# A change to a kernel

A Trainium2 kernel in raw Bass. Each change is traced through the code before it is run; then its result is given, and at the end why.

## The inputs

From the reference program:

~~~python
D_MODEL = 1024
BATCH = 1
SEQ = 512
DEPTH = 1
DEC_BATCH = 8
DEC_SEQ = 4
PAST_LEN = 4096
PAGE_SIZE = 128
MIX_WIDTH = D_MODEL
POOL_WIDTH = MIX_WIDTH // 2
POOL_WINDOWS = (2, 4, 8, 16)
POOL_GROUPS = len(POOL_WINDOWS)
POOL_GROUP_DIM = POOL_WIDTH // POOL_GROUPS
POOL_BUF = max(POOL_WINDOWS) - 1
SGU_WIDTH = MIX_WIDTH - POOL_WIDTH
SGU_HEADS = 4
SGU_HEAD_DIM = SGU_WIDTH // SGU_HEADS
CHUNK = 128
IN_WIDTH = POOL_WIDTH + 2 * SGU_WIDTH
N_EXPERTS = 32
TOP_K = 4
D_FF = D_MODEL
SWIGLU_LIMIT = 7.0
SWIGLU_ALPHA = 1.702
MOE_BLOCK = 128
PLE_DIM = 256
RMS_EPS = 1e-6
LN_EPS = 1e-5
kernel_name = "hybrid_pool_sgu_moe_decoder_step"
_drawn_inputs = setup_inputs
def setup_inputs(seed: int = 0) -> dict:
    key = jax.random.key(seed)
    ks = jax.random.split(key, 32)
    f32 = jnp.float32
    nrm = lambda k, shape, scale: jax.random.normal(k, shape, f32) * scale
    return {
        "x_prompt": nrm(ks[0], (BATCH, SEQ, D_MODEL), 1.0),
        "x_sample": nrm(ks[1], (DEC_BATCH, DEC_SEQ, D_MODEL), 1.0),
        "state_pool": nrm(ks[2], (DEPTH, DEC_BATCH, POOL_BUF, POOL_WIDTH), 1.0),
        "p_prompt": nrm(ks[3], (DEPTH, BATCH, SEQ, PLE_DIM), 1.0),
        "p_sample": nrm(ks[4], (DEPTH, DEC_BATCH, DEC_SEQ, PLE_DIM), 1.0),
        "norm_mix": 1.0 + nrm(ks[5], (DEPTH, D_MODEL), 0.01),
        "w_in": nrm(ks[6], (DEPTH, D_MODEL, IN_WIDTH), D_MODEL ** -0.5),
        "w_pool": nrm(ks[7], (DEPTH, POOL_GROUPS, POOL_GROUP_DIM, POOL_GROUP_DIM), POOL_GROUP_DIM ** -0.5),
        "pool_scale": 1.0 + nrm(ks[8], (DEPTH, POOL_GROUPS, POOL_GROUP_DIM), 0.1),
        "sgu_ln_g": 1.0 + nrm(ks[9], (DEPTH, SGU_HEADS, SGU_HEAD_DIM), 0.01),
        "sgu_ln_b": nrm(ks[10], (DEPTH, SGU_HEADS, SGU_HEAD_DIM), 0.01),
        "sgu_w": nrm(ks[11], (DEPTH, SGU_HEADS, CHUNK, CHUNK), CHUNK ** -0.5),
        "sgu_b": 1.0 + nrm(ks[12], (DEPTH, SGU_HEADS, CHUNK), 0.1),
        "w_out": nrm(ks[13], (DEPTH, MIX_WIDTH, D_MODEL), MIX_WIDTH ** -0.5),
        "norm_ffn": 1.0 + nrm(ks[14], (DEPTH, D_MODEL), 0.01),
        "w_router": nrm(ks[15], (DEPTH, D_MODEL, N_EXPERTS), D_MODEL ** -0.5),
        "b_router": nrm(ks[16], (DEPTH, N_EXPERTS), 0.01),
        "w_up": nrm(ks[17], (DEPTH, N_EXPERTS, D_MODEL, 2 * D_FF), D_MODEL ** -0.5),
        "b_up": nrm(ks[18], (DEPTH, N_EXPERTS, 2 * D_FF), 0.01),
        "w_down": nrm(ks[19], (DEPTH, N_EXPERTS, D_FF, D_MODEL), D_FF ** -0.5),
        "b_down": nrm(ks[20], (DEPTH, N_EXPERTS, D_MODEL), 0.01),
        "w_ple_gate": nrm(ks[21], (DEPTH, D_MODEL, D_MODEL), D_MODEL ** -0.5),
        "w_ple_proj": nrm(ks[22], (DEPTH, PLE_DIM, D_MODEL), PLE_DIM ** -0.5),
        "norm_final": 1.0 + nrm(ks[23], (D_MODEL,), 0.01),
    }
def setup_inputs(seed=0):
    import zlib
    import numpy as np
    out = dict(_drawn_inputs(seed))
    spreads = {}
    factors = {'sgu_ln_g': 19.588,
     'sgu_ln_b': 65.024,
     'b_up': 8.0,
     'b_down': 59.875,
     'norm_final': 194.799,
     'norm_mix': 2.748,
     'norm_ffn': 10.959,
     'b_router': 8.0}
    for name, (base, spread) in spreads.items():
        noise = np.random.default_rng([zlib.crc32(name.encode()), seed]).standard_normal(out[name].shape)
        drawn = base * np.exp(spread * noise) if base else spread * noise
        out[name] = __import__('jax').numpy.asarray(drawn.astype(out[name].dtype))
    for name, factor in factors.items():
        out[name] = (out[name] * factor).astype(out[name].dtype)
    return out
~~~

## The kernel

This version passes the check below. Parts that the changes do not touch are left out, as marked.

~~~python
from contextlib import ExitStack
import concourse.bass as bass
from concourse import mybir
F32 = mybir.dt.float32
F32R = mybir.dt.float32r
I32 = mybir.dt.int32
U32 = mybir.dt.uint32
ALU = mybir.AluOpType
ACT = mybir.ActivationFunctionType
AX = mybir.AxisListType
P = 128
RING = 6
SPLIT = 3
UP_CHUNKS = 8
DN_CHUNKS = 4
STEP_CHUNKS = UP_CHUNKS + DN_CHUNKS
FIRST_GATHER = 7
NO_ROW = 4096
def build(nc, x_prompt, x_sample, state_pool, p_prompt, p_sample, norm_mix, w_in, w_pool, pool_scale,
# ... lines 20 to 22 left out
    SEQ, D = x_prompt.shape[1:]
    DB, DS = x_sample.shape[:2]
    NS = DB * DS
    T = SEQ + NS
    TT = SEQ // P + 1
    LAST = TT - 1
    NT = [P] * LAST + [NS]
# ... lines 30 to 33 left out
    KD = D // P
    IN = w_in.shape[2]
    SG = (IN - PW) // 2
    E = w_router.shape[2]
    FF = w_down.shape[2]
    TOPK = 4
    PD = w_ple_proj.shape[1]
    KP = PD // P
    OVER = T * TOPK // P - 1
    NBLK = E + OVER + 2
    LEAD = 16
    SB = LEAD + DS
    EXT = LEAD + SEQ + DB * SB
    NORM_EPS, LN_EPS = 1e-6, 1e-5
    LIMIT, ALPHA = 7.0, 1.702
    xn_dram = nc.dram_tensor("xn_rows", [T, D], F32, kind="Internal").ap()
# ... lines 50 to 53 left out
    with ctx:
        def sb(name, shape, dt=F32, scope=ctx):
            return scope.enter_context(nc.sbuf_tensor(name, shape, dt))
        def sem(name):
            return ctx.enter_context(nc.semaphore(name))
        ident = sb("ident", [P, P])
        resid = sb("resid", [P, TT, D])
        topw = sb("topw", [P, TT, TOPK])
        code_of = sb("code_of", [P, NBLK], U32)
        token_of = sb("token_of", [P, NBLK], U32)
# ... lines 64 to 67 left out
        over_pos = sb("over_pos", [P, TT, TOPK])
        over_block = sb("over_block", [P, TT, TOPK])
        slot_iota = sb("slot_iota", [P, P])
        block_iota = sb("block_iota", [P, NBLK])
        block_expert = sb("block_expert", [P, NBLK])
        block_expert_i = sb("block_expert_i", [P, NBLK], I32)
        over_i = sb("over_i", [P, 1], I32)
        cur_expert = sb("cur_expert", [P, 1])
        bias_row = sb("bias_row", [P, 1])
        half_neg = sb("half_neg", [P, 16])
        with ExitStack() as s:
# ... lines 79 to 95 stand in the diff
            w_u_sb = sb("w_u_sb", [P, KD, SG], scope=s)
        with ExitStack() as s:
# ... lines 98 to 100 left out
        with ExitStack() as s:
            w_out_b = sb("w_out_b", [P, KD // 2, D], scope=s)
# ... lines 103 to 112 stand in the diff
                w_z_hi1 = sb("w_z_hi1", [P, KD // 2, PW], F32R, scope=s2)
            uT = sb("uT", [P, G, T], scope=s)
            gain = sb("gain", [P, D], scope=s)
            gain2 = sb("gain2", [P, D], scope=s)
            xn = sb("xn", [P, 2, D], scope=s)
# ... lines 118 to 121 left out
            with ExitStack() as s2:
                v_sb = sb("v_sb", [P, TT, SG], scope=s2)
                sumA = sb("sumA", [P, EXT], scope=s2)
# ... lines 125 to 133 stand in the diff
                sgu_w_sb = sb("sgu_w_sb", [P, G, P], scope=s2)
                wsT = sb("wsT", [P, G, P], scope=s2)
                sgu_bias = sb("sgu_bias", [P, G, P], scope=s2)
            rank = sb("rank", [P, TT, E], scope=s)
            sb("unused", [P, 2 * TT * E], scope=s)
            over_cmp = sb("over_cmp", [P, OVER + 2, E], scope=s)
            chosen = sb("chosen", [P, TT, TOPK, E], scope=s)
# ... lines 141 to 167 left out
            before = sb("before", [P, P], scope=s)
# ... lines 169 to 173 left out
            exps = sb("exps", [P, TT, TOPK], scope=s)
            exp_sum = sb("exp_sum", [P, TT], scope=s)
            exp_rcp = sb("exp_rcp", [P, TT], scope=s)
# ... lines 177 to 179 left out
            count = sb("count", [P, E], scope=s)
            over = sb("over", [P, E], scope=s)
# ... lines 182 to 184 left out
        with ExitStack() as s:
# ... lines 186 to 194 left out
            route_tmp = sb("route_tmp", [P, TT, TOPK, E], scope=s)
# ... lines 196 to 208 stand in the diff
            sq3 = sb("sq3", [P, TT], scope=s)
# ... lines 210 to 213 left out
        HT = T // 2
# ... lines 215 to 221 stand in the diff
        assert TT == 5
        JOBS = [(name, "A" if name[0] in ("xT", "v") else "V") for name in START]
        JOBS += [(("z", g), "A") for g in range(G)] + [(("newpool", 0), "A")]
        for g in range(G):
            JOBS += [(("u", g), "A"), (("pool", g), "V"), (("gating", g), "V")]
# ... lines 227 to 243 stand in the diff
            EMPTIED[name] = sum(w == who for _, w in JOBS[:n + 1])
        TOTAL = {who: sum(w == who for _, w in JOBS) for who in "AV"}
        s_job = sem("job_filled")
        s_emptied = {"A": sem("job_emptied_act"), "V": sem("job_emptied_dve")}
        def bank(name, b=0):
            return ps[:, 2 * (JOB[name] % 4) + b, :]
        def banks(name):
            n = 2 * (JOB[name] % 4)
            return ps[:, n:n + 2, :]
        def job_free(pe, name):
            n = JOB[name]
            if n >= 4:
                old, who = JOBS[n - 4]
                pe.wait_ge(s_emptied[who], EMPTIED[old])
        def job_filled(eng, name):
            eng.wait_ge(s_job, JOB[name] + 1)
        ld = {n: sem("ld_" + n) for n in (
            "gain w_v w_z w_u small pool_w state sgu ln w_out gain2 router bias ple p gain_f w_out2 w_out3".split())}
# ... lines 262 to 268 left out
        s_xn = sem("xn_ready")
# ... lines 270 to 280 left out
        s_xrow = [sem(f"xn_rows_stored_{t}") for t in range(TT)]
        s_top = sem("tops")
        s_exp = sem("exps")
        s_mask = sem("masks")
        s_route = sem("routing_ready")
        s_bias_hi = sem("bias_hi")
        s_bias = sem("bias_table")
# ... lines 288 to 290 left out
        s_lo = sem("chunk_lo")
# ... lines 292 to 298 stand in the diff
        s_xtp = sem("x_transposed")
        s_xhi = sem("xT_hi_ready")
        s_xlo = sem("xT_lo_ready")
        s_oh = sem("bias_picks_ready")
# ... lines 303 to 318 left out
        s_yk = [[sem(f"expert_rows_landed_{i}_{h}") for h in range(2)] for i in range(YB)]
# ... lines 320 to 324 left out
        s_glo = sem("gate_weights_lo")
# ... lines 326 to 334 left out
        gu = ps[:, 0:4, :].rearrange("p a b -> p (a b)")
        dn = ps[:, 4:6, :].rearrange("p a b -> p (a b)")
# ... lines 337 to 342 stand in the diff
            if not (isinstance(J, int) and STEP_CHUNKS * J + s < SPLIT):
# ... lines 344 to 356 left out
        def gate_hi_products(pe, t):
            pe.wait_ge(s_x2h, t + 1)
            pe.wait_ge(s_ghi, DN_CHUNKS)
# ... lines 360 to 365 stand in the diff
                    pe.matmul(ps[:, 2 * (t % 2) + b, :], x2T_hi[:, t % 2, k, :], gate_hi[k // 2][:, k % 2, cols],
# ... lines 367 to 379 left out
        def _(sp):
            def load(dst, src, name):
                sp.dma_start(dst, src).then_inc(ld[name], 16)
# ... lines 383 to 436 left out
            for c in range(RING - 2, RING):
# ... lines 438 to 451 stand in the diff
                step(J, J + 1, J)
            sp.wait_ge(s_route, 1)
            n_over = sp.value_load(over_i[0:1, 0:1], min_val=0, max_val=OVER)
# ... lines 455 to 465 left out
            for c in range(DN_CHUNKS):
# ... lines 467 to 483 stand in the diff
                sp.dma_start(dst, out_rows[0:NT[t], t % 2, :]).then_inc(s_ost[t % 2], 16)
            sp.wait_ge(s_ost[0], 16 * ((TT + 1) // 2))
# ... lines 486 to 488 left out
        def _(pool):
            chain = [0]
            def link(ins):
                chain[0] += 1
                ins.then_inc(s_pchain, 1)
                pool.wait_ge(s_pchain, chain[0])
# ... lines 495 to 560 left out
            pool.wait_ge(s_job, JOB[("u", G - 1)] + 1)
# ... lines 562 to 569 stand in the diff
# ... lines 570 to 611 left out
        def _(act):
# ... lines 613 to 666 left out
            act.dma_start(new_sgu_v.rearrange("a b s c -> (a b s) c"), v_sb[0:NS, LAST, :]).then_inc(s_out, 16)
            act.wait_ge(s_mix, 2 * G)
# ... lines 669 to 704 stand in the diff
                act.activation(h2T[:, t % 2, :, :], banks(("h2T", t)).rearrange("p a (b n) -> p (a b) n", n=P),
                               ACT.Copy).then_inc(s_emptied["A"], 1)
# ... lines 707 to 712 left out
            for t in range(TT):
                act.wait_ge(s_xrow[t], 16)
# ... lines 715 to 728 stand in the diff
# ... lines 729 to 739 left out
            def step(J, first=False):
# ... lines 741 to 748 left out
# ... lines 749 to 755 stand in the diff
# ... lines 756 to 780 left out
# ... lines 781 to 787 stand in the diff
# ... lines 788 to 794 left out
        def _(pe):
# ... lines 796 to 872 left out
            for g in range(G):
# ... lines 874 to 885 left out
                pe.matmul(bank(name, 1)[:, 0:NS], v_sb[0:NS, LAST, g * P:(g + 1) * P], block_w[0:NS, g, :],
                          start=True, stop=True).then_inc(s_job, 1)
# ... lines 888 to 903 stand in the diff
                    n = NT[i]
                    job_free(pe, name)
                    for ks in w_z_halves:
                        for b in range(2):
                            for k in range(ks.start, ks.stop):
# ... lines 909 to 916 left out
# ... lines 917 to 934 stand in the diff
                if 0 <= i - 2 < TT:
# ... lines 936 to 938 left out
                    pe.wait_ge(s_emptied["A"], EMPTIED[("h2T", t)])
                    pe.matmul(bank(name)[:, 0:E], ones[0:1, :], b_router_sb[:], start=True, stop=False)
# ... lines 941 to 947 stand in the diff
# ... lines 948 to 956 left out
            for t in range(TT):
                mm = pe.matmul(bank(name)[:, 0:E], ones[:], mask[:, t, :], start=(t == 0), stop=(t == LAST))
            mm.then_inc(s_job, 1)
            name = ("slots", 0)
            job_free(pe, name)
# ... lines 962 to 985 stand in the diff
                    pe.wait_ge(s_alo, u - 1)
                elif u == 1:
                    pe.wait_ge(s_xlo, 1)
                for k in range(KD):
                    mm = pe.transpose(tp[:, k * P:(k + 1) * P], x_rows[:, k * P:(k + 1) * P], ident[:])
                mm.then_inc(s_xtp, 1)
            def a_transposes(u):
                pe.wait_ge(s_act, u + 1)
                pe.wait_ge(s_xlo, u + 2)
# ... lines 995 to 1011 stand in the diff
                for k, (xh, xl, base, width) in enumerate(parts):
                    for c in range(0, width, 512):
                        mm = pe.matmul(out[:, c:c + 512], xh, w_lo[:, s % SPLIT, base + c:base + c + 512],
                                       start=False, stop=last and k == len(parts) - 1, skip_group_check=True)
                mm.then_inc(s_lused, 1)
            def up_start(u):
                pe.wait_ge(s_xhi, u + 1)
                pe.wait_ge(s_xlo, u + 1)
                pe.wait_ge(s_oh, u + 1)
# ... lines 1021 to 1027 stand in the diff
                return dn, [(aT_hi[:, 2 * c + j, :], aT_lo[:, 2 * c + j, :], j * D, D) for j in range(2)]
            def up_hi(J, s, c):
                hi_products(J, s, *up_args(c))
# ... lines 1031 to 1046 stand in the diff
                    up_hi(J, UP_CHUNKS + c, c)
# ... lines 1048 to 1053 left out
                for c in range(DN_CHUNKS):
# ... lines 1055 to 1057 left out
                    if c > 0:
                        dn_lo(J, 2 * UP_CHUNKS + c - 1, c - 1)
# ... lines 1060 to 1080 stand in the diff
                step(J)
            n_over = pe.value_load(over_i[0:1, 0:1], min_val=0, max_val=OVER)
# ... lines 1083 to 1085 left out
                        step(b + (E - 1))
# ... lines 1087 to 1098 stand in the diff
                if t >= 2:
# ... lines 1100 to 1111 left out
        def _(dve):
            chain = [0]
            def link(ins):
                chain[0] += 1
                ins.then_inc(s_chain, 1)
                dve.wait_ge(s_chain, chain[0])
# ... lines 1118 to 1196 left out
            dve.tensor_copy(scaleT[:], bank(name, 1)[:, G * n:G * n + G]).then_inc(s_emptied["V"], 1)
# ... lines 1198 to 1233 left out
                dve.tensor_copy(logits[:, t, :], bank(name)[:, 0:E]).then_inc(s_emptied["V"], 1)
# ... lines 1235 to 1247 left out
            for i in range(TT + 2):
# ... lines 1249 to 1257 left out
                if i < TT:
# ... lines 1259 to 1261 left out
                    if i >= 2:
                        job_filled(dve, ("h2T", i - 2))
                        dve.wait_ge(s_xrow[i - 2], 16)
                    dve.scalar_tensor_tensor(out=xn[:, i % 2, :], in0=resid[:, i, :], scalar=rstd2[:, i:i + 1], in1=gain2[:],
# ... lines 1266 to 1273 stand in the diff
                dve.tensor_tensor(w_lo[:, s % SPLIT, :], raw[:, s % RING, :], w_hi[:, s % SPLIT, :].bitcast(F32),
                                  ALU.subtract).then_inc(s_lo, 1)
# ... lines 1276 to 1278 left out
            def by_choice(a):
                return a.rearrange("p t (k o) -> p t k o", o=1)
# ... lines 1281 to 1287 stand in the diff
            dve.tensor_tensor(route_tmp[:], chosen[:], per_expert(bank(name)[:, 0:TT * E].rearrange("p (t e) -> p t e", e=E)),
                              ALU.mult).then_inc(s_emptied["V"], 1)
# ... lines 1290 to 1297 stand in the diff
            dve.tensor_copy(count[:], bank(name)[:, 0:E]).then_inc(s_emptied["V"], 1)
            dve.wait_ge(s_emptied["V"], EMPTIED[name])
            dve.tensor_scalar(over_depth[:], pos[:], float(2 * P), None, ALU.is_ge)
            link(dve.tensor_scalar(over[:], count[:], float(P + 1), None, ALU.is_ge))
            job_filled(dve, ("slots", 0))
# ... lines 1303 to 1308 stand in the diff
                                             op0=ALU.is_ge, op1=ALU.add)
# ... lines 1310 to 1320 left out
            link(dve.tensor_tensor(over_rows[:],
                                   block_iota[:, 0:OVER + 2].rearrange("p (o a b) -> p o a b", o=1, a=1).to_broadcast(
                                       [P, TT, TOPK, OVER + 2]),
# ... lines 1324 to 1334 stand in the diff
                moe["n"] += 1
                ins.then_inc(s_chain, 1)
                dve.wait_ge(s_chain, moe["base"] + moe["n"])
# ... lines 1338 to 1341 left out
            def stage(J):
                dve.wait_ge(s_gather, 16 * J + 48)
# ... lines 1344 to 1351 stand in the diff
                dve.wait_ge(s_xhi, u + 1)
# ... lines 1353 to 1362 left out
            def activation(u):
                dve.wait_ge(s_gs, u + 1)
                dve.wait_ge(s_lin, u + 1)
                dve.scalar_tensor_tensor(out=lin[:], in0=lin[:], scalar=1.0, in1=glu[:], op0=ALU.add,
                                         op1=ALU.mult).then_inc(s_act, 1)
# ... lines 1368 to 1388 left out
                                   ALU.is_le))
# ... lines 1390 to 1412 stand in the diff
            moe["base"] = before_steps + LINKS
# ... lines 1414 to 1418 left out
            with dve.If(n_over > 0):
                with dve.Fori(0, OVER) as b:
                    with dve.If(b < n_over):
# ... lines 1422 to 1431 stand in the diff
            for c in range(DN_CHUNKS):
# ... lines 1433 to 1438 stand in the diff
                tail[0] += 1
                ins.then_inc(s_tchain, 1)
                dve.wait_ge(s_tchain, tail[0])
# ... lines 1442 to 1449 stand in the diff
                    ins = dve.scalar_tensor_tensor(out=x, in0=yk[:, k, :], scalar=topw[0:n, t, k:k + 1], in1=x,
# ... lines 1451 to 1486 left out
def kernel(**inputs):
# ... lines 1488 to 1493 left out
    for name in _INS:
        a = _np.ascontiguousarray(inputs[name])
        arrays[f"in_{name}_dram"] = a
        args.append(nc.dram_tensor(f"in_{name}_dram", a.shape, _mybir.dt.from_np(a.dtype), kind="ExternalInput").ap())
    for i, shape in enumerate(_OUTS):
        args.append(nc.dram_tensor(f"out_{i}_dram", shape, _mybir.dt.from_np(_np.dtype("float32")), kind="ExternalOutput").ap())
# ... lines 1500 to 1502 left out
~~~

## The check

Each version is built for the chip and then run in the instruction-level simulator with its race detector on. The run must end, and the outputs must be finite and agree with the reference within bounds. A version can fail by a data race, a semaphore race, a deadlock, NaN or inf, wrong values, a read of memory that it has not written, or a refusal by the build. The simulator fills memory that was never written with NaN and refuses most reads of bytes that still belong to an earlier tile.

## Change 1, to the kernel above

~~~diff
--- before.py
+++ after.py
@@ -79,17 +79,28 @@
             xTh = sb("xTh", [P, KD, T], F32R, scope=s)
         with ExitStack() as s:
             bias_hl = sb("bias_hl", [P, 2 * FF + D], F32R, scope=s)
-        gate_hi3 = sb("gate_hi3", [P, 2, D], F32R)
-        junk_t = sb("junk_t", [P, D])
+        with ExitStack() as s:
+            gate_hi3 = sb("gate_hi3", [P, 2, D], F32R, scope=s)
+        sb("bias_hl_up", [P, 2 * FF])
+        with ExitStack() as s:
+            junk_t = sb("junk_t", [P, D], scope=s)
+        sb("bias_hl_dn", [P, D])
+        with ExitStack() as s:
+            gain_f = sb("gain_f", [P, D], scope=s)
         x_rows = sb("x_rows", [P, D])
-        picks = sb("picks", [P, 2, TT, P])
+        gates = sb("gates", [P, TT, 4, E])
         with ExitStack() as s:
             xT = sb("xT", [P, KD, TT * P], scope=s)
         with ExitStack() as s:
             xTl = sb("xTl", [P, KD, TT * P], F32R, scope=s)
         with ExitStack() as s:
             bias_raw = sb("bias_raw", [P, 2 * FF + D], scope=s)
-        ple = sb("ple", [P, TT, D])
+        with ExitStack() as s:
+            gate = sb("gate", [P, 2, D], scope=s)
+        w_proj_sb = sb("w_proj_sb", [P, KP, D])
+        p_sb = sb("p_sb", [P, TT, PD])
+        pT = sb("pT", [P, KP, T])
+        gatesT = sb("gatesT", [P, T], F32R)
         with ExitStack() as s:
             w_v_sb = sb("w_v_sb", [P, KD, SG], scope=s)
             w_z_sb = sb("w_z_sb", [P, KD, PW], scope=s)
@@ -103,10 +114,10 @@
             w_out_a = sb("w_out_a", [P, KD // 2, D], scope=s)
         with ExitStack() as s:
             raw = sb("raw", [P, RING, 2 * FF], scope=s)
-        sb("raw_0_1", [P, 2, 2 * FF])
-        x2T_hi = sb("x2T_hi", [P, 2, KD, P], F32R)
-        x2T_lo = sb("x2T_lo", [P, 2, KD, P], F32R)
-        sb("raw_4_5", [P, 2, 2 * FF])
+        with ExitStack() as s:
+            gate_lo = sb("gate_lo", [P, KD, D], F32R, scope=s)
+        sb("raw_slots", [P, 4, 2 * FF])
+        yk0 = sb("raw_4_5", [P, TOPK, D])
         with ExitStack() as s:
             ext = sb("ext", [P, G, EXT], scope=s)
             with ExitStack() as s2:
@@ -125,9 +136,8 @@
                 sumB = sb("sumB", [P, EXT], scope=s2)
                 diff = sb("diff", [P, T], scope=s2)
                 gated = sb("gated", [P, T], scope=s2)
-            w_proj_sb = sb("w_proj_sb", [P, KP, D], scope=s)
-            pT = sb("pT", [P, KP, T], scope=s)
-            p_sb = sb("p_sb", [P, TT, PD], scope=s)
+            picks = sb("picks", [P, TOPK, TT, P], scope=s)
+            sb("v_and_sums", [P, KP * D + TT * PD + KP * T - TOPK * TT * P], scope=s)
             chosen_row = sb("chosen_row", [P, TT, TOPK, E], scope=s)
             with ExitStack() as s2:
                 w_pool_sb = sb("w_pool_sb", [P, G, P], scope=s2)
@@ -196,13 +206,14 @@
             over_rows = sb("over_rows", [P, TT, TOPK, OVER + 2], scope=s)
             sb("rest_of_ln", [P, FF - TT * TOPK * (E + OVER + 2)], scope=s)
             oh_up = sb("oh_up", [P, P], F32R, scope=s)
-            oh_dn = sb("oh_dn", [P, P], F32R, scope=s)
-        with ExitStack() as s:
-            gate_lo = sb("gate_lo", [P, KD, D], F32R, scope=s)
-            gate = sb("gate", [P, 2, D], scope=s)
+            sb("unused_picks", [P, P], scope=s)
+        with ExitStack() as s:
+            ple = sb("ple", [P, TT, D], scope=s)
+            yk1 = sb("yk1", [P, TOPK, D], scope=s)
+            x2T_hi = sb("x2T_hi", [P, 2, KD, P], F32R, scope=s)
+            x2T_lo = sb("x2T_lo", [P, 2, KD, P], F32R, scope=s)
             out_rows = sb("out_rows", [P, 2, D], scope=s)
-            gain_f = sb("gain_f", [P, D], scope=s)
-            sb("aT_and_y_rows", [P, 3, D], scope=s)
+            sb("y_rows_kept", [P, D], scope=s)
             gate_hi = [sb(f"gate_hi{i}", [P, 2, D], F32R, scope=s) for i in range(2)]
             sb("bias_picks", [P, 2, P], scope=s)
             gate_hi += [sb("gate_hi2", [P, 2, D], F32R, scope=s), gate_hi3]
@@ -215,7 +226,7 @@
         assert SEQ > HT
         STORES = 3 + DB
         YB = 2
-        YK_SLOT = (4, 0)
+        YK = (yk0, yk1)
         ps = ctx.enter_context(nc.psum_tensor("ps", [P, 8, 512], F32))
         START = [("xT", 0), ("v", 0), ("xT", 1), ("xT", 2), ("v", 1), ("xT", 3), ("xT", 4), ("v", 2), ("misc", 0), ("v", 3),
                  ("blockw", 0), ("v", 4)]
@@ -227,17 +238,13 @@
         for t in range(TT + 2):
             if t < TT:
                 JOBS.append((("out", t), "V"))
-            if t == LAST:
-                JOBS += [(("pT", i), "A") for i in range(TT)]
-            if t == TT:
-                JOBS.append((("ple", 0), "A"))
             if 0 <= t - 1 < TT:
                 JOBS.append((("h2T", t - 1), "A"))
             if 0 <= t - 2 < TT:
                 JOBS.append((("logits", t - 2), "V"))
-        JOBS += [(("ple", 1), "A"), (("rank", 0), "V"), (("count", 0), "V"), (("slots", 0), "V")] + [(("ple", t), "A") for t in range(2, LAST)]
-        JOBS += [(("over", 0), "V"), (("ple", LAST), "A")]
-        assert TT == 5 and all(n % 4 != 3 for n in range(len(JOBS) - 2, len(JOBS)))
+        JOBS += [(("pT", i), "A") for i in range(TT)]
+        JOBS += [(("rank", 0), "V"), (("count", 0), "V"), (("slots", 0), "V"), (("gatesT", 0), "V")]
+        assert TT == 5 and (len(JOBS) - 1) % 4 != 3
         JOB = {name: n for n, (name, _) in enumerate(JOBS)}
         EMPTIED = {}
         for n, (name, who) in enumerate(JOBS):
@@ -292,7 +299,13 @@
         s_hused = sem("chunk_hi_used")
         s_lused = sem("chunk_lo_used")
         s_picks = sem("picks_ready")
-        s_picked = sem("picks_used")
+        s_overps = sem("over_slots_summed")
+        s_gates = sem("gates_ready")
+        s_gthi = sem("gatesT_hi")
+        s_bdp = sem("b_down_summed")
+        s_bd = sem("b_down_added")
+        s_plep = sem("embedding_done")
+        s_ple = sem("embedding_copied")
         s_code = sem("row_codes_ready")
         s_stage = sem("columns_staged")
         s_gather = sem("x_rows_landed")
@@ -337,6 +350,9 @@
         tp = ps[:, 6:8, :].rearrange("p a b -> p (a b)")
         def wait_lo(eng, J, s):
             eng.wait_ge(s_lo, STEP_CHUNKS * J + s + 1)
+        over_sum = ps[:, 4, 0:OVER + 2]
+        def tail_banks(i):
+            return ps[:, 2 * (i % 2):2 * (i % 2) + 2, :]
         def wait_hi(eng, J, s):
             eng.wait_ge(s_hi, STEP_CHUNKS * J + s + 1)
         def wait_split_used(eng, used, J, s):
@@ -360,6 +376,8 @@
             pe.wait_ge(s_glo, DN_CHUNKS)
             if t >= 2:
                 pe.wait_ge(s_gate, t - 1)
+            else:
+                pe.wait_ge(s_ple, TT - 1 + t)
             for b in range(2):
                 cols = slice(b * 512, (b + 1) * 512)
                 for k in range(KD):
@@ -438,14 +456,15 @@
                 load_up(0, c, 0, c)
             sp.wait_ge(s_mix, 2 * G)
             sp.wait_ge(s_out, 16 * STORES)
-            load(w_proj_sb[:], w_ple_proj.rearrange("a (k p) n -> p (a k) n", p=P), "ple")
+            for t in range(TT):
+                sp.wait_ge(s_xn, TT + t + 1)
+                sp.dma_start(xn_dram[t * P:t * P + NT[t], :], xn[0:NT[t], t % 2, :]).then_inc(s_xrow[t], 16)
+            sp.wait_ge(s_bias, 3)
             load(p_sb[:, 0:LAST, :], p_prompt[0, 0].rearrange("(t p) n -> p t n", p=P), "p")
             load(p_sb[0:NS, LAST, :], p_sample.rearrange("a b s n -> (a b s) n"), "p")
-            for t in range(TT):
-                sp.wait_ge(s_xn, TT + t + 1)
-                sp.dma_start(xn_dram[t * P:t * P + NT[t], :], xn[0:NT[t], t % 2, :]).then_inc(s_xrow[t], 16)
             for c in (*range(RING - 2), *range(RING, UP_CHUNKS)):
                 if c == FIRST_GATHER:
+                    load(w_proj_sb[:], w_ple_proj.rearrange("a (k p) n -> p (a k) n", p=P), "ple")
                     sp.wait_ge(s_gather, 16)
                 load_up(0, c, 0, c)
             with sp.Fori(0, E - 1) as J:
@@ -467,17 +486,15 @@
                 raw_free(J, STEP_CHUNKS + c)
                 sp.dma_start(raw[:, c, :].rearrange("p (j n) -> p j n", j=2), gate_v[c]).then_inc(ring[c], 16)
             sp.wait_ge(s_atp, n_over + E)
+            sp.wait_ge(s_gather, 16 * n_over + 16 * (E + 1))
             sp.dma_start(gain_f[:], norm_final.partition_broadcast(P)).then_inc(ld["gain_f"], 16)
             sp.wait_ge(s_scat, 16 * n_over + 16 * E)
             y4 = y4_dram.rearrange("(t k) d -> t (k d)", k=TOPK)
             for t in range(TT):
-                if t == 1:
-                    sp.wait_ge(s_glo, 2)
                 if t >= YB:
                     sp.wait_ge(s_comb, t - YB + 1)
-                i = YK_SLOT[t % YB]
                 for h in range(2):
-                    sp.dma_start(raw[0:NT[t], i + h, :], y4[t * P:t * P + NT[t], h * 2 * D:(h + 1) * 2 * D]).then_inc(s_yk[t % YB][h], 16)
+                    sp.dma_start(YK[t % YB][0:NT[t], 2 * h:2 * h + 2, :].rearrange("p k d -> p (k d)"), y4[t * P:t * P + NT[t], h * 2 * D:(h + 1) * 2 * D]).then_inc(s_yk[t % YB][h], 16)
             for t in range(TT):
                 sp.wait_ge(s_orow, t + 1)
                 dst = y_prompt[0, t * P:(t + 1) * P, :] if t < LAST else y_sample.rearrange("b s d -> (b s) d")
@@ -562,8 +579,10 @@
             pool.memset(x_rows[:], 0.0).then_inc(s_xzero, 1)
             pool.wait_ge(s_xzero, 1)
             pool.wait_ge(s_sum, G)
-            pool.memset(bias_hl[2 * E:P, :].bitcast(F32), 0.0).then_inc(s_bias, 1)
+            pool.memset(bias_hl[2 * E:P, 0:2 * FF].bitcast(F32), 0.0).then_inc(s_bias, 1)
             pool.wait_ge(s_bias, 1)
+            pool.memset(bias_hl[3 * E:P, 2 * FF:].bitcast(F32), 0.0).then_inc(s_bias, 1)
+            pool.wait_ge(s_bias, 2)
             pool.wait_ge(s_sum, G)
             for t in range(TT):
                 pool.wait_ge(s_var, TT + t + 1)
@@ -669,36 +688,28 @@
             act.wait_ge(s_out, 16 * STORES)
             for i in range(2):
                 act.dma_start(bias_raw[i * E:(i + 1) * E, 0:2 * FF], b_up[0]).then_inc(ld["bias"], 16)
+            for i in range(3):
                 act.dma_start(bias_raw[i * E:(i + 1) * E, 2 * FF:], b_down[0]).then_inc(ld["bias"], 16)
             def square2(t):
                 act.wait_ge(s_emptied["V"], EMPTIED[("out", t)])
                 act.wait_ge(s_sq, TT + t)
                 act.activation(junk[:], resid[:, t, :], ACT.Square, accum_out=sq2[:, t:t + 1]).then_inc(s_sq, 1)
             def bias_high():
-                act.wait_ge(ld["bias"], 64)
-                act.activation(bias_hl[0:2 * E, :], bias_raw[0:2 * E, :], ACT.Copy).then_inc(s_bias_hi, 1)
+                act.wait_ge(ld["bias"], 80)
+                act.activation(bias_hl[0:2 * E, 0:2 * FF], bias_raw[0:2 * E, 0:2 * FF], ACT.Copy)
+                act.activation(bias_hl[0:3 * E, 2 * FF:], bias_raw[0:3 * E, 2 * FF:], ACT.Copy).then_inc(s_bias_hi, 1)
             def p_transposed(t):
                 job_filled(act, ("pT", t))
                 n = NT[t]
                 act.activation(pT[:, :, t * P:t * P + n],
                                bank(("pT", t))[:, 0:KP * P].rearrange("p (k n) -> p k n", n=P)[:, :, 0:n],
                                ACT.Copy).then_inc(s_emptied["A"], 1)
-            def ple_out(t):
-                job_filled(act, ("ple", t))
-                act.activation(ple[0:NT[t], t, :], banks(("ple", t))[0:NT[t]].rearrange("p a n -> p (a n)"),
-                               ACT.Copy).then_inc(s_emptied["A"], 1)
             square2(0)
             for t in range(TT):
                 if t + 1 < TT:
                     square2(t + 1)
                 if t == 1:
                     bias_high()
-                if t == LAST - 1:
-                    for i in range(TT):
-                        p_transposed(i)
-                if t == LAST:
-                    act.wait_ge(s_bias, 2)
-                    ple_out(0)
                 if t >= 2:
                     act.wait_ge(s_job, JOB[("logits", t - 2)] + 1)
                 job_filled(act, ("h2T", t))
@@ -715,14 +726,15 @@
             act.wait_ge(s_job, JOB[("logits", LAST)] + 1)
             hi_part(0, 0)
             hi_part(0, 1)
-            ple_out(1)
+            for t in range(TT):
+                p_transposed(t)
             for t in range(TT):
                 act.wait_ge(s_top, t + 1)
                 act.activation(exps[:, t, :], top8[:, t, 0:TOPK], ACT.Exp, bias=neg_max[:, t:t + 1],
                                accum_out=exp_sum[:, t:t + 1]).then_inc(s_exp, 1)
             hi_part(0, 2)
-            ple_out(2)
-            ple_out(3)
+            job_filled(act, ("gatesT", 0))
+            act.activation(gatesT[:], banks(("gatesT", 0)).rearrange("p a n -> p (a n)")[:, 0:T], ACT.Copy).then_inc(s_gthi, 1)
             def xT_high(u):
                 act.wait_ge(s_xtp, u + 1)
                 act.activation(xT_hi[:].rearrange("p k n -> p (k n)"), tp, ACT.Copy).then_inc(s_xhi, 1)
@@ -749,7 +761,6 @@
                 xT_high(J + 2)
                 swish(J + 1)
             xT_high(0)
-            ple_out(LAST)
             for s in range(3, UP_CHUNKS):
                 hi_part(0, s)
             act.wait_ge(s_lused, UP_CHUNKS)
@@ -781,7 +792,10 @@
             y_out(J, J * STEP_CHUNKS + STEP_CHUNKS)
             gate_high(2)
             gate_high(3)
-            act.wait_ge(s_glo, DN_CHUNKS)
+            for t in range(TT):
+                act.wait_ge(s_plep, t + 1)
+                act.activation(ple[0:NT[t], t, :], tail_banks(t + 1)[0:NT[t]].rearrange("p a n -> p (a n)"),
+                               ACT.Copy).then_inc(s_ple, 1)
             for t in range(TT):
                 act.wait_ge(s_x2tp, t + 1)
                 if t >= 2:
@@ -888,16 +902,6 @@
             pe.wait_ge(ld["w_out"], 16)
             pe.wait_ge(ld["router"], 32)
             pe.wait_ge(s_const, 13)
-            def embedding(t):
-                name = ("ple", t)
-                n = NT[t]
-                job_free(pe, name)
-                pe.wait_ge(s_emptied["A"], EMPTIED[("pT", t)])
-                for b in range(2):
-                    for k in range(KP):
-                        mm = pe.matmul(bank(name, b)[0:n, :], pT[:, k, t * P:t * P + n], w_proj_sb[:, k, b * 512:(b + 1) * 512],
-                                       start=(k == 0), stop=(k == KP - 1))
-                mm.then_inc(s_job, 1)
             for i in range(TT + 2):
                 if i < TT:
                     name = ("out", i)
@@ -917,18 +921,6 @@
                                 mm = pe.matmul(bank(name, b)[0:n, :], rows_k, w, start=(k == 0), stop=(k == KD - 1),
                                                skip_group_check=True)
                     mm.then_inc(s_job, 1)
-                if i == LAST:
-                    pe.wait_ge(ld["ple"], 16)
-                    pe.wait_ge(ld["p"], 32)
-                    for t in range(TT):
-                        name = ("pT", t)
-                        n = NT[t]
-                        job_free(pe, name)
-                        for k in range(KP):
-                            mm = pe.transpose(bank(name)[:, k * P:k * P + n], p_sb[0:n, t, k * P:(k + 1) * P], ident[0:n, 0:n])
-                        mm.then_inc(s_job, 1)
-                if i == TT:
-                    embedding(0)
                 if 0 <= i - 1 < TT:
                     pe.wait_ge(s_xn, TT + i)
                     transposes(("h2T", i - 1), xn[:, (i - 1) % 2, :])
@@ -941,7 +933,14 @@
                     for k in range(KD):
                         mm = pe.matmul(bank(name)[:, 0:E], h2T[:, t % 2, k, :], w_router_sb[:, k, :], start=False, stop=(k == KD - 1))
                     mm.then_inc(s_job, 1)
-            embedding(1)
+            pe.wait_ge(ld["p"], 32)
+            for t in range(TT):
+                name = ("pT", t)
+                n = NT[t]
+                job_free(pe, name)
+                for k in range(KP):
+                    mm = pe.transpose(bank(name)[:, k * P:k * P + n], p_sb[0:n, t, k * P:(k + 1) * P], ident[0:n, 0:n])
+                mm.then_inc(s_job, 1)
             name = ("rank", 0)
             job_free(pe, name)
             pe.wait_ge(s_mask, TT)
@@ -962,24 +961,23 @@
             for k in range(TOPK):
                 pe.wait_ge(s_picks, k + 1)
                 for t in range(TT):
-                    mm = pe.matmul(bank(name)[:, 0:E], picks[:, k % 2, t, :], chosen_row[:, t, k, :],
+                    mm = pe.matmul(bank(name)[:, 0:E], picks[:, k, t, :], chosen_row[:, t, k, :],
                                    start=(k == 0 and t == 0), stop=(k == TOPK - 1 and t == LAST))
-                if k < TOPK - 1:
-                    mm.then_inc(s_picked, 1)
             mm.then_inc(s_job, 1)
-            embedding(2)
-            embedding(3)
+            name = ("gatesT", 0)
+            job_free(pe, name)
+            pe.wait_ge(s_gates, 1)
+            for t in range(TT):
+                mm = pe.transpose(bank(name, t // 4)[:, (t % 4) * P:(t % 4) * P + NT[t]],
+                                  gates[0:NT[t], t].rearrange("p g e -> p (g e)"), ident[0:NT[t], 0:NT[t]])
+            mm.then_inc(s_job, 1)
             def over_slots():
-                name = ("over", 0)
-                job_free(pe, name)
                 for k in range(TOPK):
                     pe.wait_ge(s_picks, TOPK + k + 1)
                     for t in range(TT):
-                        mm = pe.matmul(bank(name)[:, 0:OVER + 2], picks[:, k % 2, t, :], over_rows[:, t, k, :],
+                        mm = pe.matmul(over_sum, picks[:, k, t, :], over_rows[:, t, k, :],
                                        start=(k == 0 and t == 0), stop=(k == TOPK - 1 and t == LAST))
-                    if k < TOPK - 1:
-                        mm.then_inc(s_picked, 1)
-                mm.then_inc(s_job, 1)
+                mm.then_inc(s_overps, 1)
             def x_transposes(u):
                 pe.wait_ge(s_gather, 16 * u + 16)
                 if not (isinstance(u, int) and u <= 1):
@@ -995,17 +993,13 @@
                 for k in range(KD):
                     mm = pe.transpose(tp[:, k * P:(k + 1) * P], lin[:, k * P:(k + 1) * P], ident[:])
                 mm.then_inc(s_atp, 1)
-            def bias(out, oh, lo, hi):
-                for c in range(lo, hi, 512):
-                    pe.matmul(out[:, c - lo:c - lo + 512], oh[:], bias_hl[:, c:c + 512], start=True, stop=False,
-                              skip_group_check=True)
-            def hi_products(J, s, out, parts):
+            def hi_products(J, s, out, parts, fresh=False):
                 wait_hi(pe, J, s)
                 for xs in (0, 1):
                     for xh, xl, base, width in parts:
                         for c in range(0, width, 512):
                             mm = pe.matmul(out[:, c:c + 512], (xh, xl)[xs], w_hi[:, s % SPLIT, base + c:base + c + 512],
-                                           start=False, stop=False, skip_group_check=True)
+                                           start=(fresh and xs == 0 and base == 0), stop=False, skip_group_check=True)
                 mm.then_inc(s_hused, 1)
             def lo_products(J, s, out, parts, last):
                 wait_lo(pe, J, s)
@@ -1021,7 +1015,8 @@
                 if not (isinstance(u, int) and u == 0):
                     pe.wait_ge(s_lin, u)
                     pe.wait_ge(s_glu, u)
-                bias(gu, oh_up, 0, 2 * FF)
+                for c in range(0, 2 * FF, 512):
+                    pe.matmul(gu[:, c:c + 512], oh_up[:], bias_hl[:, c:c + 512], start=True, stop=False, skip_group_check=True)
             def up_args(c):
                 return gu, [(xT_hi[:, c, :], xT_lo[:, c, :], 0, 2 * FF)]
             def dn_args(c):
@@ -1031,16 +1026,14 @@
             def up_lo(J, s, c):
                 lo_products(J, s, *up_args(c), c == UP_CHUNKS - 1)
             def dn_hi(J, s, c):
-                hi_products(J, s, *dn_args(c))
+                hi_products(J, s, *dn_args(c), fresh=(c == 0))
             def dn_lo(J, s, c):
                 lo_products(J, s, *dn_args(c), c == DN_CHUNKS - 1)
             def dn_start(u):
                 pe.wait_ge(s_ahi, u + 1)
                 pe.wait_ge(s_alo, u + 1)
-                pe.wait_ge(s_oh, u + 2)
                 if not (isinstance(u, int) and u == 0):
                     pe.wait_ge(s_y, u)
-                bias(dn, oh_dn, 2 * FF, 2 * FF + D)
             def step(J, has_dn=True):
                 up_start(J + 1)
                 for c in range(UP_CHUNKS):
@@ -1060,21 +1053,20 @@
                     else:
                         up_lo(J, 2 * UP_CHUNKS - 1, UP_CHUNKS - 1)
                         x_transposes(J + 2)
-            pe.wait_ge(s_bias, 2)
-            pe.wait_ge(s_emptied["A"], TOTAL["A"] - 1)
-            pe.wait_ge(s_emptied["V"], TOTAL["V"] - 1)
+            pe.wait_ge(s_bias, 4)
+            pe.wait_ge(s_emptied["A"], TOTAL["A"])
+            pe.wait_ge(s_emptied["V"], EMPTIED[("slots", 0)])
             x_transposes(0)
-            over_slots()
-            embedding(LAST)
-            pe.wait_ge(s_emptied["A"], TOTAL["A"])
             pe.wait_ge(s_emptied["V"], TOTAL["V"])
             up_start(0)
             for c in range(UP_CHUNKS):
                 up_hi(0, c, c)
                 if c > 0:
                     up_lo(0, c - 1, c - 1)
-            x_transposes(1)
+                if c == UP_CHUNKS - 2:
+                    x_transposes(1)
             up_lo(0, UP_CHUNKS - 1, UP_CHUNKS - 1)
+            over_slots()
             step(0, has_dn=False)
             step(1)
             with pe.Fori(2, E - 1) as J:
@@ -1087,12 +1079,35 @@
             J = n_over + (E - 1)
             a_transposes(J)
             dn_lo(J, UP_CHUNKS - 1, DN_CHUNKS - 1)
+            def b_down_sum(t):
+                if t >= 2:
+                    pe.wait_ge(s_bd, t - 1)
+                for b in range(2):
+                    mm = pe.matmul(tail_banks(t)[0:NT[t], b, :], gatesT[:, t * P:t * P + NT[t]],
+                                   bias_hl[:, 2 * FF + b * 512:2 * FF + (b + 1) * 512], start=True, stop=True)
+                mm.then_inc(s_bdp, 1)
+            def embedding(t):
+                pe.wait_ge(ld["ple"], 16)
+                pe.wait_ge(s_bd, min(TT - 1 + t, TT))
+                if t >= 2:
+                    pe.wait_ge(s_ple, t - 1)
+                for b in range(2):
+                    for k in range(KP):
+                        mm = pe.matmul(tail_banks(t + 1)[0:NT[t], b, :], pT[:, k, t * P:t * P + NT[t]],
+                                       w_proj_sb[:, k, b * 512:(b + 1) * 512], start=(k == 0), stop=(k == KP - 1))
+                mm.then_inc(s_plep, 1)
+            for t in range(3):
+                b_down_sum(t)
             dn_start(J)
             for c in range(DN_CHUNKS):
                 dn_hi(J, UP_CHUNKS + c, c)
                 if c > 0:
                     dn_lo(J, UP_CHUNKS + c - 1, c - 1)
             dn_lo(J, UP_CHUNKS + DN_CHUNKS - 1, DN_CHUNKS - 1)
+            for t in range(3, TT):
+                b_down_sum(t)
+            for t in range(TT):
+                embedding(t)
             pe.wait_ge(s_y, n_over + E)
             def x2_transposes(t):
                 pe.wait_ge(s_comb, t + 1)
@@ -1266,8 +1281,10 @@
                                              op0=ALU.mult, op1=ALU.mult).then_inc(s_xn, 1)
                 if i == 2:
                     dve.wait_ge(s_bias_hi, 1)
-                    dve.tensor_tensor(bias_hl[E:2 * E, :], bias_raw[E:2 * E, :], bias_hl[E:2 * E, :].bitcast(F32),
-                                      ALU.subtract).then_inc(s_bias, 1)
+                    dve.tensor_tensor(bias_hl[E:2 * E, 0:2 * FF], bias_raw[E:2 * E, 0:2 * FF],
+                                      bias_hl[E:2 * E, 0:2 * FF].bitcast(F32), ALU.subtract).then_inc(s_bias, 1)
+                    dve.tensor_tensor(bias_hl[2 * E:3 * E, 2 * FF:], bias_raw[2 * E:3 * E, 2 * FF:],
+                                      bias_hl[2 * E:3 * E, 2 * FF:].bitcast(F32), ALU.subtract).then_inc(s_bias, 1)
             def lo_part(J, s):
                 wait_split_used(dve, s_lused, J, s)
                 wait_hi(dve, J, s)
@@ -1281,7 +1298,7 @@
             def per_expert(a):
                 return a.rearrange("p t (o e) -> p t o e", o=1).to_broadcast([P, TT, TOPK, E])
             def pick_slots(k, at):
-                dve.tensor_tensor(picks[:, k % 2], slot_iota[:].rearrange("p (o n) -> p o n", o=1).to_broadcast([P, TT, P]),
+                dve.tensor_tensor(picks[:, k], slot_iota[:].rearrange("p (o n) -> p o n", o=1).to_broadcast([P, TT, P]),
                                   at[:, :, k:k + 1].to_broadcast([P, TT, P]), ALU.is_equal).then_inc(s_picks, 1)
             name = ("rank", 0)
             job_filled(dve, name)
@@ -1290,8 +1307,6 @@
             dve.wait_ge(s_emptied["V"], EMPTIED[name])
             link(dve.tensor_reduce(pos[:], route_tmp[:], AX.X, ALU.add))
             for k in range(TOPK):
-                if k >= 2:
-                    dve.wait_ge(s_picked, k - 1)
                 pick_slots(k, pos)
             name = ("count", 0)
             job_filled(dve, name)
@@ -1303,6 +1318,17 @@
             dve.tensor_scalar(code_of[:, 0:E], bank(("slots", 0))[:, 0:E], float(NO_ROW), None, ALU.add).then_inc(s_emptied["V"], 1)
             dve.wait_ge(s_emptied["V"], EMPTIED[("slots", 0)])
             dve.tensor_scalar(token_of[:, 0:E], code_of[:, 0:E], 2, None, ALU.logical_shift_right).then_inc(s_code, 1)
+            dve.memset(gates[:, :, 3, :], 0.0)
+            dve.wait_ge(s_exp, TT)
+            link(dve.reciprocal(exp_rcp[:], exp_sum[:]))
+            link(dve.tensor_tensor(topw[:], exps[:], exp_rcp[:].rearrange("p (t o) -> p t o", o=1).to_broadcast([P, TT, TOPK]),
+                                   ALU.mult))
+            link(dve.tensor_tensor(route_tmp[:], chosen[:], by_choice(topw[:]).to_broadcast([P, TT, TOPK, E]), ALU.mult))
+            link(dve.tensor_reduce(gates[:, :, 0, :], route_tmp[:].rearrange("p t k e -> p t e k"), AX.X, ALU.add))
+            for g in range(1, 3):
+                ins = dve.tensor_copy(gates[:, :, g, :], gates[:, :, 0, :])
+            ins.then_inc(s_gates, 1)
+            lo_part(0, 1)
             for m in range(2, TT):
                 if m > 2:
                     dve.scalar_tensor_tensor(out=over_depth[:], in0=pos[:], scalar=float(m * P), in1=over_depth[:],
@@ -1324,11 +1350,10 @@
                                    by_choice(over_block[:]).to_broadcast([P, TT, TOPK, OVER + 2]), ALU.is_equal))
             link(dve.tensor_tensor(over_rows[:], over_rows[:], by_choice(row_code[:]).to_broadcast([P, TT, TOPK, OVER + 2]),
                                    ALU.mult))
-            for k in range(TOPK):
-                if k >= 2:
-                    dve.wait_ge(s_picked, TOPK - 1 + k - 1)
-                pick_slots(k, over_pos)
-            lo_part(0, 1)
+            dve.wait_ge(s_gthi, 1)
+            dve.tensor_tensor(gatesT[E:2 * E, :], banks(("gatesT", 0))[E:2 * E].rearrange("p a n -> p (a n)")[:, 0:T],
+                              gatesT[E:2 * E, :].bitcast(F32), ALU.subtract).then_inc(s_emptied["V"], 1)
+            dve.wait_ge(s_emptied["V"], EMPTIED[("gatesT", 0)])
             LINKS = 1
             moe = {"base": 0, "n": 0}
             def mlink(ins):
@@ -1344,8 +1369,7 @@
                 dve.tensor_copy(gather_col[:], token_of[:, bass.ds(J + 3, 1)])
                 stage_scatter(J).then_inc(s_stage, 1)
             def bias_picks(u):
-                dve.tensor_copy(cur_expert[:], block_expert[:, bass.ds(u, 1)])
-                mlink(dve.tensor_copy(oh_dn[:], oh_up[:].bitcast(F32)))
+                mlink(dve.tensor_copy(cur_expert[:], block_expert[:, bass.ds(u, 1)]))
                 dve.tensor_scalar(oh_up[:], bias_row[:, 0:1].to_broadcast([P, P]), cur_expert[:, 0:1], None,
                                   ALU.is_equal).then_inc(s_oh, 1)
             def xT_low(u):
@@ -1390,23 +1414,18 @@
             mlink(dve.tensor_reduce(block_expert[:, E:], over_cmp[:], AX.X, ALU.add))
             dve.tensor_copy(block_expert_i[:], block_expert[:]).then_inc(s_route, 1)
             dve.wait_ge(s_route, 1)
-            mlink(dve.memset(oh_up[:].bitcast(F32), 0.0))
-            dve.wait_ge(s_exp, TT)
-            mlink(dve.reciprocal(exp_rcp[:], exp_sum[:]))
-            dve.tensor_tensor(topw[:], exps[:], exp_rcp[:].rearrange("p (t o) -> p t o", o=1).to_broadcast([P, TT, TOPK]), ALU.mult)
             bias_picks(0)
-            job_filled(dve, ("over", 0))
-            dve.tensor_scalar(code_of[:, E:], bank(("over", 0))[:, 0:OVER + 2], float(NO_ROW), None,
-                              ALU.add).then_inc(s_emptied["V"], 1)
-            dve.wait_ge(s_emptied["V"], EMPTIED[("over", 0)])
-            mlink(dve.tensor_scalar(token_of[:, E:], code_of[:, E:], 2, None, ALU.logical_shift_right))
             xT_low(0)
-            dve.wait_ge(s_emptied["A"], TOTAL["A"])
+            for k in range(TOPK):
+                pick_slots(k, over_pos)
             for s in range(2, UP_CHUNKS):
                 lo_part(0, s)
             clamps(0, UP_CHUNKS)
             bias_picks(1)
             xT_low(1)
+            dve.wait_ge(s_overps, 1)
+            mlink(dve.tensor_scalar(code_of[:, E:], over_sum, float(NO_ROW), None, ALU.add))
+            mlink(dve.tensor_scalar(token_of[:, E:], code_of[:, E:], 2, None, ALU.logical_shift_right))
             before_steps = moe["base"] + moe["n"]
             moe["base"] = before_steps
             step(0, first=True)
@@ -1422,10 +1441,17 @@
                         moe["base"] = (b + (E - 1)) * LINKS + before_steps
                         step(b + (E - 1))
             J = n_over + (E - 1)
+            def b_down_add(t):
+                dve.wait_ge(s_bdp, t + 1)
+                n = NT[t]
+                dve.tensor_tensor(resid[0:n, t, :], resid[0:n, t, :], tail_banks(t)[0:n].rearrange("p a n -> p (a n)"),
+                                  ALU.add).then_inc(s_bd, 1)
             for x in range(DN_CHUNKS):
                 lo_part(J, UP_CHUNKS + x)
                 if x == 0:
                     aT_low(J)
+                if x >= 1:
+                    b_down_add(x - 1)
                 if x == 2:
                     stage_scatter(J).then_inc(s_stage, 1)
             dve.wait_ge(s_lused, n_over * STEP_CHUNKS + E * STEP_CHUNKS)
@@ -1433,6 +1459,8 @@
                 dve.wait_ge(s_ghi, c + 1)
                 dve.tensor_tensor(gate_lo[:, 2 * c:2 * c + 2, :].rearrange("p j n -> p (j n)"), raw[:, c, :],
                                   gate_hi[c][:].rearrange("p j n -> p (j n)").bitcast(F32), ALU.subtract).then_inc(s_glo, 1)
+            for t in range(3, TT):
+                b_down_add(t)
             dve.wait_ge(ld["gain_f"], 16)
             tail = [0]
             def tlink(ins):
@@ -1442,8 +1470,7 @@
             def combine(t):
                 n = NT[t]
                 x = resid[0:n, t, :]
-                i = YK_SLOT[t % YB]
-                yk = raw[0:n, i:i + 2, :].rearrange("p a (b d) -> p (a b) d", d=D)
+                yk = YK[t % YB][0:n]
                 for k in range(TOPK):
                     if k % 2 == 0:
                         dve.wait_ge(s_yk[t % YB][k // 2], 16 * (t // YB + 1))
~~~

### Trace

**1. Hunks.**
- SBUF: `gate_hi3` and `junk_t` become scoped overlays, and `gain_f` moves to one over `x_rows`. `gates` replaces the top-level `picks`. `gate`, `w_proj_sb`, `p_sb`, `pT`, `gatesT` replace `ple`. `gate_lo` lies over `raw`, and `yk0` is raw slots 4 and 5. `picks` gets four slots where `w_proj_sb` stood. The tail scope is reordered and `oh_dn` is gone.
- JOBS: the `ple` and `over` jobs go, `pT` moves, `gatesT` is added.
- New semaphores: `s_overps`, `s_gates`, `s_gthi`, `s_bdp`, `s_bd`, `s_plep`, `s_ple`. `s_picked` goes.
- SP: p loads wait `s_bias` 3; the w_proj load goes to chunk 7; YK loads change.
- Pool, ACT, DVE: `bias_hl` is split into up and down parts, the down part over 3E rows.
- PE: `over_slots` follows `up_lo(0, 7)`; `x_transposes(1)` is one chunk earlier; down products open with `fresh`; `b_down_sum` and `embedding` join the tail.
- DVE: gates are computed, `gatesT` low rows subtracted, `b_down_add` added, the `TOTAL["A"]` wait removed.

**2. Job banks.** START has 12 jobs, z 4, newpool 1, three per group 12, so 29. The out/h2T/logits loop adds 15, to 44. `pT` is 44..48, rank 49, count 50, slots 51, `gatesT` 52. 52 % 4 = 0 gives banks 0 and 1; the assertion holds. Slots use banks 6 and 7, and `x_transposes(0)` follows `pe.wait_ge(s_emptied["V"], EMPTIED[("slots", 0)])`. Job 52 waits for job 48, emptied by A. `up_start(0)` follows the full V count, which the `gatesT` subtract completes after `dve.wait_ge(s_gthi, 1)`, so ACT has finished reading too. Closed.

**3. gatesT values.** `gates[0:n, t]` is [n, 128], so its transpose has 128 rows. t = 0..3 fill bank 0 and t = 4 fills 32 columns of bank 1; 512 + 32 = T = 544. Rows are gate, gate, gate, zero. ACT rounds all; DVE turns rows 32..63 into the low part. `bias_hl` down rows are hi, hi, lo, zero. The sum is hi·hi + lo·hi + hi·lo. The row starts 0, 32, 64, 96 are quadrant starts. Pool zeroes rows 96 up, so no row is unwritten.

**4. s_bias.** Pool makes 1 and 2, DVE 3 and 4. Could SP at 3 load `p_sb` over `bias_raw` while DVE's second subtract still reads it? `w_proj_sb` takes words 0..2047 of that area and `p_sb` 2048..3327; the down part of `bias_raw` is 2048..3071, so the overlap is real and 3 alone does not cover it. SP, however, has already passed `sp.wait_ge(s_xn, TT + t + 1)` for t = 4. That increment comes from DVE's i = 4 instruction, queued behind both subtracts at i = 2. The Trainium skill's PSUM page says VectorE queues are strict FIFO. Its VectorE page warns that a dependent read still needs a semaphore; here the s_xn wait is that semaphore, on a later completion. It closes there. Could DVE's increments meet Pool's wait for 2? DVE's i = 2 comes after Pool's second-norm work, which Pool begins after both waits; DVE's own wait is in lines left out.

**5. First unit deadlock.** SP loads p, then chunks 0..3, 6, 7. ACT does `hi_part(0,0)`, `(0,1)`, `pT`, exps, `hi_part(0,2)`, `gatesT`. DVE needs `s_exp` for the gates, then `lo_part(0,1)`, whose high half precedes `pT`. `gatesT` needs PE, which needs only `s_gates`. `hi_part(0,3)` waits for PE's first chunk, which needs `xT_low(0)` and `bias_picks(0)`; both precede `lo_part(0,2)`. No cycle shows.

**6. picks lifetime.** The second `pick_slots` run overwrites the first picks after `job_filled(dve, ("slots", 0))`, so the old reads are done. PE now reads `picks` and `over_rows` after `up_lo(0, 7)`, and DVE meanwhile runs `lo_part(0, 2..7)` and `clamps(0, 8)`. Does `picks` lie under a buffer written there? The ext scope and the expert scope start at one base. Printed terms before `picks`: ext 2752, uT 2176, gains 2048, xn 2048, in all 9024 words, plus lines 118 to 121, left out. The expert scope's own buffers are also left out. The removed `dve.wait_ge(s_emptied["A"], TOTAL["A"])` stood just before `lo_part(0, 2)`, which suggests an overlap with what `embedding(LAST)` read, in the same place. If `picks` shares bytes with `w_lo` slot 2 or with `lin`, a race follows; in `aT` it would be safe, since `a_transposes(0)` is later on PE. The offsets cannot be formed, so this remains a risk rather than a finding.

**7. over_sum.** Bank 4 is outside gu (0..3) and tp (6, 7). The first down product waits for `s_alo`, made by DVE after it reads `over_sum`. Safe. `code_of[:, E:]` is ready before step 0's staging.

**8. Down products.** `start=(fresh and xs == 0 and base == 0)`: chunk 0, part j = 0, at columns 0 and 512, one start in each of banks 4 and 5. Later products accumulate. Correct. `LINKS = 1` still matches one `mlink` in `bias_picks`. `oh_up` is rewritten for u = 1 after `clamps`, so PE's read is over.

**9. Tail banks.** Sums 0, 1, 2 use pairs 0, 1, 0. Sum 2 waits `s_bd` 1, which DVE gives after `lo_part(J, 9)`; what this needs of PE is already issued. Sum 3 needs 2, sum 4 needs 3. `embedding(0)` uses pair 1 and waits 4; `embedding(1)` uses pair 0 and waits 5; then `s_ple` t-1. `gate_hi_products(0)` uses pair 0, last held by embedding 3, and waits `s_ple` 4; t = 1 waits 5. DVE's adds 3 and 4 follow `s_ghi` 4, which ACT gives before its copies. No cycle.

**10. Overlays in the tail.** `gate_lo` pair c is raw slot c exactly, a same-address subtract after `s_ghi`. `gate` lies on `w_proj_sb`; ACT has waited `s_plep` 5. `gain_f` lies on `x_rows`; SP waits the last gather and `s_atp`. `gate_hi3` covers the up part of `bias_hl` only, `junk_t` the down part, used after combine. `ple` is 5D in a scope whose first 12D the split buffers plausibly hold; ACT writes it after all down products. `yk0`/`yk1` loads follow every scatter.

**11. Forecast.** No certain fault. The riskiest printed access, `p_sb` over `bias_raw`, closes with the s_xn wait. The late read of `picks` is the weak point; it would fail as a data race if its hidden offset meets `w_lo` slot 2 or `lin`. A pass is somewhat more likely.

Verdict before the run: it passes the check (chance of passing: 62 in 100).

### Result

The version failed with a data race.

~~~text
RaceCondition: Single-core race (core 0)
WRITE(xT) without proper synchronization with prior op READ(w_v_sb) which is PE instruction #57, but this WRITE is only synchronized with PE instructions through #48.
Prior Instruction I-1507 :  PE Matmult wait:S[ld_w_v]>=32 out=[dt.float32@ps_set+3072:[[4096, 128], [1, 512]]] in=[dt.float32@w_v_sb_set:[[4096, 128], [1, 512]], dt.float32@xT_set+256:[[5120, 128], [1, 128]]] start_tensor_calc=True stop_tensor_calc=False tile_size=(128, 128) tile_position=(0, 0) 
Current Instruction I-804 : ACT Activation wait:S[job_filled]>=6 out=[dt.float32@xT_set+384:[[5120, 128], [640, 8], [1, 128]]] in=[dt.float32@ps_set+1024:[[4096, 128], [1, 1024]], 0, 1, 0] func=ActivationFunctionType.Copy  update:S[job_emptied_act]++1
~~~

## Trying a fix

ACT's copy into `xT` at column 384 (tile 3, waiting `job_filled` 6) is ordered after PE only through #48. PE #57, waiting `ld_w_v` 32, is the first product of `("v", 2)`, reading `w_v_sb` columns 0..511. The tensors share bytes. Scoped `xT` needs 8 * 640 = 5120 words, formerly reserved by `ple`. Its replacements reserve 2048 + 1280 + 1088 + 544 = 4960, ending with `gatesT`, so `w_v_sb` begins 160 words inside `xT`. Offset 4960 is k = 7, column 480, which tile 3 reaches. `xTl` has the same size and overhang. Both are live beside the weights, so they need separate bytes, not another wait. Reserving 160 words after `gatesT` mends both. The other printed overlays `gate`, `gain_f`, `junk_t`, `gate_hi3`, `bias_raw` and `gate_lo` fit their reservations.

~~~diff
--- before.py
+++ after.py
@@ -102,4 +102,5 @@
         pT = sb("pT", [P, KP, T])
         gatesT = sb("gatesT", [P, T], F32R)
+        sb("rest_of_xT", [P, KD * TT * P - KP * D - TT * PD - KP * T - T])
         with ExitStack() as s:
             w_v_sb = sb("w_v_sb", [P, KD, SG], scope=s)
~~~

The reservation becomes 5120 words again, so `xT` and `xTl` both end where `w_v_sb` begins. The printed top-level buffers there total 9856 words against 10496 before the change, so space should hold, and no semaphore count moves. The risk is a second fault hidden by this early one: `over_slots` reads `picks` late, while DVE writes `w_lo` and later `lin`, whose offsets are left out and may meet it. That keeps the chance near even. Chance of passing: 50 in 100.

The patched version failed with a data race.

~~~text
RaceCondition: Single-core race (core 0)
WRITE(w_lo) without proper synchronization with prior op WRITE(picks) which is DVE instruction #246, but this WRITE is only synchronized with DVE instructions through #243.
Prior Instruction I-4225 : DVE TensorTensor out=[dt.float32@picks_set:[[2560, 128], [1, 640]]] in=[dt.float32@slot_iota_set:[[128, 128], [0, 5], [1, 128]], dt.float32@over_pos_set:[[20, 128], [4, 5], [0, 128]]] op=AluOpType.is_equal  update:S[picks_ready]++1
Current Instruction I-4230 : DVE TensorTensor wait:S[chunk_hi]>=3 out=[dt.float32r@w_lo_set+4096:[[6144, 128], [1, 2048]]] in=[dt.float32@raw_set+4096:[[12288, 128], [1, 2048]], dt.float32@w_hi_set+4096:[[6144, 128], [1, 2048]]] op=AluOpType.subtract  update:S[chunk_lo]++1
~~~

### A second try, on top of the first

The first fault is gone, and a hidden one shows. DVE #246 writes `picks` at offset 0 from `over_pos`: k = 0 of the second batch. I-4230, `lo_part(0, 2)`, writes `w_lo_set+4096`, slot 2, ordered only after DVE #243. The two share bytes, so Step 6's risk is real. The change moved `picks` under the split buffers, removed the wait before `lo_part(0, 2)`, and put `over_slots()` after `up_lo(0, 7)`, which needs chunks 2 and 5 split into slot 2. A wait alone would deadlock: DVE would wait for sums that PE issues only after chunk 7's low part. So the sums are moved ahead of the unit, with DVE waiting `s_overps` 1 before reusing slot 2. PE counts all eight picks first, so that wait orders both writes and reads, and also covers `clamps` writing `lin`, which likely lies near.

~~~diff
--- before.py
+++ after.py
@@ -1060,4 +1060,5 @@
             x_transposes(0)
             pe.wait_ge(s_emptied["V"], TOTAL["V"])
+            over_slots()
             up_start(0)
             for c in range(UP_CHUNKS):
@@ -1068,5 +1069,4 @@
                     x_transposes(1)
             up_lo(0, UP_CHUNKS - 1, UP_CHUNKS - 1)
-            over_slots()
             step(0, has_dn=False)
             step(1)
@@ -1420,4 +1420,5 @@
             for k in range(TOPK):
                 pick_slots(k, over_pos)
+            dve.wait_ge(s_overps, 1)
             for s in range(2, UP_CHUNKS):
                 lo_part(0, s)
@@ -1425,5 +1426,4 @@
             bias_picks(1)
             xT_low(1)
-            dve.wait_ge(s_overps, 1)
             mlink(dve.tensor_scalar(code_of[:, E:], over_sum, float(NO_ROW), None, ALU.add))
             mlink(dve.tensor_scalar(token_of[:, E:], code_of[:, E:], 2, None, ALU.logical_shift_right))
~~~

PE reaches `over_slots` after `x_transposes(0)` and the full V count, so bank 4, last used by job 50, is empty. DVE's `xT_low(0)` and four picks need nothing later from PE, so no cycle forms. `over_sum` survives until the first down product, which waits `s_alo`. Counts stay equal. The remaining risk is another overlay in the tail or first unit that the two early stops hid, such as a reordered buffer over left-out ones. Chance of passing: 66 in 100.

The patched version passed the check.

The run confirms both repairs together; the pad was also seen to remove the `xT` report. The patched version was not run on a chip. The patch cures both faults, and gives up the change's late place for the over sums: PE now does them before the first unit, and DVE waits for them before `lo_part(0, 2)`. That `lin` "likely lies near" is a guess at left-out lines; no run tested it.

## Why change 1 failed

The deciding rule comes from the code and the messages: buffers live together must not share bytes. `ple`, exactly as large as `xT`, used to push the weights clear of it. The second fault follows the same rule: bytes stay reserved until their last read. `picks` used to be a top-level buffer. The report names two writes of DVE; by the code, PE's late sums come after `up_lo(0, 7)`, which needs chunk 2 split, so they would read `picks` already overwritten. On a chip the first fault would do harm as well (not run): the activation overwrites projection weights that later v matmuls read.

The trace in hindsight. Step 10 went through the overlays of the tail only, and no step added up what replaced `ple` over `xT`. Step 1 recorded that replacement without comparing sizes, and Step 4 laid `p_sb` out from that base, words 2048 to 3327, but looked only at `bias_raw`. Step 11's "No certain fault" was therefore false, and so was its naming of `p_sb` over `bias_raw` as the riskiest printed access.

Step 6 suspected `picks`, partly from a removed wait, and named slot 2 of `w_lo`. The second run bore that out once the first fault no longer stopped the program. The step could not form the offset from the printed lines, so calling it a risk was fair. The removed wait deserved more weight: it stood before the very write that was later reported.

To carry over. Where a buffer that also served as cover for a closed scope is replaced by smaller ones, add up the words of the replacements against the largest of the scopes beneath, all its buffers counted. A shortfall moves the next allocation into a buffer that may still be live. Where a buffer loses its own bytes, or its reads move later, ask what is written over it before the last read.
